# A change to a kernel

A Trainium2 kernel in Tile for eight cores. Each change is traced through the code before it is run; then its result is given, and at the end why.

## The reference

~~~python
import jax, jax.numpy as jnp
from jax import lax
import numpy as np
D_MODEL = 2048
BATCH = 1
SEQ = 512
DEPTH = 1
A_HEAD_DIM = 128
A_WIDTH = D_MODEL // 2
A_HEADS = A_WIDTH // A_HEAD_DIM
A_CHUNK = 64
B_HEAD_DIM = 128
B_WIDTH = D_MODEL // 2
B_HEADS = B_WIDTH // B_HEAD_DIM
Q_BLOCK = 128
D_FF = -(-(8 * D_MODEL) // (3 * 256)) * 256
N_IN = 4 * A_WIDTH + 3 * B_WIDTH + B_HEADS + 2 * D_MODEL
RMS_EPS = 1e-6
kernel_name = "hgrn2_fox_gated_parallel_sandwich_block"
def _in_split_points():
    sizes = [A_WIDTH] * 4 + [B_WIDTH] * 3 + [B_HEADS, D_MODEL, D_MODEL]
    return [int(v) for v in np.cumsum(sizes)[:-1]]
def rms_norm(x, w):
    xf = x.astype(jnp.float32)
    y = xf * lax.rsqrt(jnp.mean(xf * xf, axis=-1, keepdims=True) + RMS_EPS)
    return (y * w.astype(jnp.float32)).astype(x.dtype)
def hgrn2_mixer(q, f_logit, i, g, lb, norm_w):
    B, S, _ = q.shape
    H, D, C = A_HEADS, A_HEAD_DIM, A_CHUNK
    z = f_logit.astype(jnp.float32)
    lb = lb.astype(jnp.float32)
    log_f = jnp.log(lb + (1.0 - lb) * jax.nn.sigmoid(z))
    k = (1.0 - lb) * jax.nn.sigmoid(-z)
    def to_chunks(t):
        return t.astype(jnp.float32).reshape(B, S // C, C, H, D).transpose(1, 0, 3, 2, 4)
    causal = jnp.tril(jnp.ones((C, C), dtype=bool))[None, None, :, :, None]
    def step(state, inp):
        qc, kc, vc, gc = inp
        b = jnp.cumsum(gc, axis=2)
        o_inter = jnp.einsum('bhtk,bhkv->bhtv', qc * jnp.exp(b), state)
        diff = jnp.where(causal, b[:, :, :, None, :] - b[:, :, None, :, :], -jnp.inf)
        scores = jnp.einsum('bhtsk,bhsk->bhts', qc[:, :, :, None, :] * jnp.exp(diff), kc)
        o_intra = jnp.einsum('bhts,bhsv->bhtv', scores, vc)
        b_last = b[:, :, -1:, :]
        k_dec = kc * jnp.exp(b_last - b)
        new_state = jnp.exp(b_last[:, :, 0, :])[..., None] * state + jnp.einsum('bhsk,bhsv->bhkv', k_dec, vc)
        return new_state, o_inter + o_intra
    state0 = jnp.zeros((B, H, D, D), jnp.float32)
    _, o = lax.scan(step, state0, (to_chunks(q), to_chunks(k), to_chunks(i), to_chunks(log_f)))
    o = o.transpose(1, 0, 3, 2, 4).reshape(B, S, H, D)
    o = rms_norm(o, norm_w) * jax.nn.silu(g.astype(jnp.float32).reshape(B, S, H, D))
    return o.reshape(B, S, A_WIDTH).astype(q.dtype)
def fox_mixer(q, k, v, f_logit):
    B, S, _ = q.shape
    H, D, Qb = B_HEADS, B_HEAD_DIM, Q_BLOCK
    n_blk = S // Qb
    qh = q.reshape(B, S, H, D).transpose(0, 2, 1, 3) * (D ** -0.5)
    kh = k.reshape(B, S, H, D).transpose(0, 2, 1, 3)
    vh = v.reshape(B, S, H, D).transpose(0, 2, 1, 3)
    cum = jnp.cumsum(jax.nn.log_sigmoid(f_logit.astype(jnp.float32)), axis=1).transpose(0, 2, 1)
    q_blocks = qh.reshape(B, H, n_blk, Qb, D).transpose(2, 0, 1, 3, 4)
    c_blocks = cum.reshape(B, H, n_blk, Qb).transpose(2, 0, 1, 3)
    pos_k = jnp.arange(S)
    def block(args):
        idx, q_blk, c_blk = args
        pos_q = idx * Qb + jnp.arange(Qb)
        s = jnp.einsum('bhqd,bhkd->bhqk', q_blk, kh).astype(jnp.float32)
        s = s + c_blk[..., None] - cum[:, :, None, :]
        s = jnp.where((pos_q[:, None] >= pos_k[None, :])[None, None], s, -jnp.inf)
        p = jax.nn.softmax(s, axis=-1)
        return jnp.einsum('bhqk,bhkd->bhqd', p.astype(vh.dtype), vh)
    out = lax.map(block, (jnp.arange(n_blk), q_blocks, c_blocks))
    return out.transpose(1, 0, 3, 2, 4).reshape(B, S, B_WIDTH)
def setup_float32(seed: int = 0) -> dict:
    key = jax.random.key(0)
    ks = jax.random.split(key, 14)
    f32 = jnp.float32
    def dense(k, fan_in, fan_out):
        return jax.random.normal(k, (DEPTH, fan_in, fan_out), f32) * fan_in ** -0.5
    def gain(k, n):
        return 1.0 + 0.02 * jax.random.normal(k, (DEPTH, n), f32)
    return {
        "x": jax.random.normal(ks[0], (BATCH, SEQ, D_MODEL), f32),
        "w_in": dense(ks[1], D_MODEL, N_IN),
        "b_fox_f": 0.1 * jax.random.normal(ks[2], (DEPTH, B_HEADS), f32),
        "hgrn_lb_logits": jax.random.normal(ks[3], (DEPTH + 1, A_WIDTH), f32),
        "hgrn_norm_w": gain(ks[4], A_HEAD_DIM),
        "w_up_a": dense(ks[5], A_WIDTH, D_MODEL),
        "w_up_b": dense(ks[6], B_WIDTH, D_MODEL),
        "w_o": dense(ks[7], D_MODEL, D_MODEL),
        "norm_mix_pre": gain(ks[8], D_MODEL),
        "norm_mix_post": gain(ks[9], D_MODEL),
        "norm_ffn_pre": gain(ks[10], D_MODEL),
        "norm_ffn_post": gain(ks[11], D_MODEL),
        "w_ffn_in": dense(ks[12], D_MODEL, 2 * D_FF),
        "w_ffn_down": dense(ks[13], D_FF, D_MODEL),
    }
def reference_float32(x, w_in, b_fox_f, hgrn_lb_logits, hgrn_norm_w, w_up_a, w_up_b, w_o,
              norm_mix_pre, norm_mix_post, norm_ffn_pre, norm_ffn_post, w_ffn_in, w_ffn_down):
    split_points = _in_split_points()
    lb_table = jnp.cumsum(jax.nn.softmax(hgrn_lb_logits.astype(jnp.float32), axis=0), axis=0)
    for l in range(DEPTH):
        h = rms_norm(x, norm_mix_pre[l])
        proj = h @ w_in[l]
        a_q, a_f, a_i, a_g, b_q, b_k, b_v, b_f, g_a, g_b = jnp.split(proj, split_points, axis=-1)
        y_a = hgrn2_mixer(a_q, a_f, a_i, a_g, lb_table[l], hgrn_norm_w[l]) @ w_up_a[l]
        y_b = fox_mixer(b_q, b_k, b_v, b_f + b_fox_f[l]) @ w_up_b[l]
        merged = jax.nn.sigmoid(g_a) * y_a + jax.nn.sigmoid(g_b) * y_b
        x = x + rms_norm(merged @ w_o[l], norm_mix_post[l])
        h = rms_norm(x, norm_ffn_pre[l])
        gate, up = jnp.split(h @ w_ffn_in[l], 2, axis=-1)
        x = x + rms_norm((jax.nn.silu(gate) * up) @ w_ffn_down[l], norm_ffn_post[l])
    return x
_drawn_inputs = setup_float32
def setup_float32(seed=0):
    import zlib
    import numpy as np
    out = dict(_drawn_inputs(seed))
    spreads = {}
    factors = {'b_fox_f': 3.012,
     'hgrn_norm_w': 5.039,
     'norm_mix_post': 3.387,
     'norm_ffn_pre': 3.452,
     'norm_ffn_post': 5.033}
    for name, (base, spread) in spreads.items():
        noise = np.random.default_rng([zlib.crc32(name.encode()), seed]).standard_normal(out[name].shape)
        drawn = base * np.exp(spread * noise) if base else spread * noise
        out[name] = __import__('jax').numpy.asarray(drawn.astype(out[name].dtype))
    for name, factor in factors.items():
        out[name] = (out[name] * factor).astype(out[name].dtype)
    return out
def setup_inputs():
    return {k: jnp.asarray(v).astype(jnp.bfloat16) for k, v in setup_float32(0).items()}
def reference(**inputs):
    out = reference_float32(**{k: v.astype(jnp.float32) for k, v in inputs.items()})
    return jax.tree.map(lambda v: v.astype(jnp.bfloat16), out)
~~~

## The kernel

This version passes the check below. Parts that the changes do not touch are left out, as marked.

~~~python
from contextlib import ExitStack
from concourse import mybir
import concourse.bass as bass
from concourse.masks import make_identity
ALL = ("core_a", "core_b", "hbm")
BF = mybir.dt.bfloat16
F32 = mybir.dt.float32
I32 = mybir.dt.int32
ACT = mybir.ActivationFunctionType
ALU = mybir.AluOpType
AX = mybir.AxisListType
S, D, HD, FF = 512, 2048, 128, 5632
EPS = 1e-6
def input_shard_spec():
    return {
        "b_fox_f": (None, ALL),
        "hgrn_lb_logits": (None, ALL),
        "w_up_a": (None, None, ALL),
        "w_up_b": (None, None, ALL),
        "w_o": (None, None, ALL),
        "w_ffn_down": (None, None, ALL),
        "norm_mix_post": (None, ALL),
        "norm_ffn_pre": (None, ALL),
        "norm_ffn_post": (None, ALL),
    }
def kernel(tc, ins, outs):
# ... lines 27 to 29 left out
    V, A, G, T = nc.vector, nc.scalar, nc.gpsimd, nc.tensor
    with tc.sbuf_pool(name="sb", bufs=1) as sb, tc.psum_pool(name="ps", bufs=1) as ps:
        def st(shape, dt, name, tag=None, bufs=1):
            return sb.tile(shape, dt, name=name, tag=tag or name, bufs=bufs)
        cur = [sb]
        def et(shape, dt, name, tag=None, bufs=1):
            return cur[0].tile(shape, dt, name=name, tag=tag or name, bufs=bufs)
        NB = {"mm": 3, "hx": 2, "fx": 2, "up": 1}
        def pt(tag, name, dt=F32):
            return ps.tile([128, 512 if dt == F32 else 1024], dt, name=name, tag=tag, bufs=NB[tag])
# ... lines 40 to 43 left out
        xs = st([128, 4, D], BF, "xs", tag="B")
        xv = ins["x"][0].rearrange("(c p) d -> p c d", p=128)
        w_in = ins["w_in"][0].rearrange("(k p) n -> p k n", p=128)
        w1 = st([128, 16, 900], BF, "w1", tag="W1")
        w2 = st([128, 16, 512], BF, "w2", tag="W2")
        for c in range(2):
            nc.sync.dma_start(out=xs[:, c], in_=xv[:, c])
        pid = nc.sync.partition_id()
        def wslice(dst, col0, width):
            nc.sync.dma_start(out=dst, in_=w_in[:, :, bass.ds(pid * width + col0, width)])
        wslice(w2[:, :, 0:256], 7176, 256)
        for c in range(2, 4):
            nc.sync.dma_start(out=xs[:, c], in_=xv[:, c])
        wslice(w1[:, :, 0:128], 1024, 128)
        wslice(w1[:, :, 128:256], 0, 128)
        wslice(w1[:, :, 256:384], 2048, 128)
        wslice(w1[:, :, 384:512], 6144, 128)
        wslice(w1[:, :, 512:640], 3072, 128)
        bf_b = st([128, 1], BF, "bf_b")
        with nc.allow_non_contiguous_dma(reason="single gate column"):
            wslice(w1[:, :, 640:641], 7168, 1)
            nc.sync.dma_start(out=bf_b[:], in_=ins["b_fox_f"][0].partition_broadcast(128))
        wslice(w1[:, :, 644:772], 4096, 128)
        wslice(w1[:, :, 772:900], 5120, 128)
        wslice(w2[:, :, 256:512], 9224, 256)
        wu = st([128, 2, 8, 256], BF, "wu")
        wo = st([128, 16, 256], BF, "wo")
        nc.sync.dma_start(out=wu[:, 0], in_=ins["w_up_a"][0].rearrange("(r p) c -> p r c", p=128))
        nc.sync.dma_start(out=wu[:, 1], in_=ins["w_up_b"][0].rearrange("(r p) c -> p r c", p=128))
        wpost = st([128, 256], BF, "wpost")
        wpre = st([128, 256], BF, "wpre")
        wfpost = st([128, 256], BF, "wfpost")
        xo = st([128, 4, 256], BF, "xo")
        with nc.allow_non_contiguous_dma(reason="small vectors"):
            nc.sync.dma_start(out=wpost[:], in_=ins["norm_mix_post"][0].partition_broadcast(128))
            nc.sync.dma_start(out=wpre[:], in_=ins["norm_ffn_pre"][0].partition_broadcast(128))
            nc.sync.dma_start(out=wfpost[:], in_=ins["norm_ffn_post"][0].partition_broadcast(128))
        nc.sync.dma_start(out=xo[:], in_=xv[:, :, bass.ds(pid * 256, 256)])
        wfi = ins["w_ffn_in"][0].rearrange("(k p) n -> p k n", p=128)
        wfk = {}
        held = st([1, 8], BF, "held")
        def gate(src):
            nc.sync.dma_start(out=held[:], in_=src)
        def load_wf(t, k0):
            n_ = t.shape[1]
            for j in range(n_):
                wfk[k0 + j] = t[:, j]
            ks = slice(k0, k0 + n_)
            for lo, n, off in ((0, 704, 0), (768, 640, FF), (704, 64, FF + 640)):
                nc.sync.dma_start(out=t[:, :, lo : lo + n], in_=wfi[:, ks, bass.ds(pid * 704 + off, n)])
        nc.sync.dma_start(out=wo[:], in_=ins["w_o"][0].rearrange("(r p) c -> p r c", p=128))
        ms = ExitStack()
        ms.enter_context(tc.manual_schedule())
        ident = st([128, 128], BF, "ident")
        make_identity(nc, ident[:])
        mhalf = st([128, 4], F32, "mhalf")
        G.memset(mhalf[:], -0.5)
        tri = st([128, 512], BF, "tri")
        negm = st([128, 128], BF, "negm")
        masks = st([128, 6, 32], F32, "masks")
        sD = st([128, 4, 128], BF, "sD")
        tio = st([128, 32], I32, "tio")
        G.iota(tio[:], pattern=[[1, 32]], base=0, channel_multiplier=0)
        pio = st([128, 32], I32, "pio")
        G.iota(pio[:], pattern=[[0, 32]], base=0, channel_multiplier=1)
        G.memset(tri[:], 1.0)
        G.affine_select(out=tri[:], in_=tri[:], pattern=[[1, 512]], compare_op=ALU.is_ge, fill=0.0, base=0, channel_multiplier=-1)
        G.memset(negm[:], 0.0)
        G.affine_select(out=negm[:], in_=negm[:], pattern=[[-1, 128]], compare_op=ALU.is_ge, fill=-1e30, base=0, channel_multiplier=1)
        G.memset(sD[:], 0.0)
        V.tensor_scalar(pio[:], pio[:], 31, None, op0=ALU.bitwise_and)
        xio = st([128, 32], I32, "xio")
        V.tensor_tensor(xio[:], tio[:], pio[:], op=ALU.bitwise_xor)
        gtm = st([128, 32], F32, "gtm")
        V.tensor_tensor(gtm[:], tio[:], pio[:], op=ALU.is_gt)
        for l in range(5):
            tmp = st([128, 32], I32, "mtmp", bufs=2)
            V.tensor_scalar(tmp[:], xio[:], l, None, op0=ALU.arith_shift_right)
            V.scalar_tensor_tensor(masks[:, l], tmp[:], 1.0, gtm[:], op0=ALU.is_equal, op1=ALU.mult)
        V.tensor_scalar(masks[:, 5], xio[:], 0.0, None, op0=ALU.is_equal)
        sspart = st([128, 4, 2], F32, "sspart")
        rx = st([128, 4], F32, "rx")
        xT = st([128, 16, S], BF, "xT", tag="C")
        NA = 1152
        jxs = st([128, 2, D], BF, "jxs", tag="D")
        def norm0(c):
            jA = jxs[:, c % 2]
            A.activation(jA[:, 0:NA], xs[:, c, 0:NA], ACT.Square, accum_out=sspart[:, c, 0:1])
            V.tensor_tensor_reduce(jA[:, NA:D], xs[:, c, NA:D], xs[:, c, NA:D], 1.0, 0.0, ALU.mult, ALU.add, sspart[:, c, 1:2])
            sv = st([128, 1], F32, "sv", tag="sv", bufs=2)
            V.tensor_scalar(sv[:], sspart[:, c, 0:1], sspart[:, c, 1:2], D * EPS, op0=ALU.add, op1=ALU.add)
            G.tensor_tensor(rx[:, c : c + 1], sv[:], mhalf[:, 0:1], op=ALU.pow)
            dg = st([128, 128], BF, "dg", tag="dg", bufs=2)
            G.tensor_scalar(dg[:], ident[:], rx[:, c : c + 1], float(D) ** 0.5, op0=ALU.mult, op1=ALU.mult)
            return dg
        def turn(c, dg):
            for k4 in range(4):
                tp = pt(("mm", "fx", "hx", "up")[k4], "tp")
                for k in range(4):
                    T.matmul(tp[:, k * 128 : k * 128 + 128], xs[:, c, (k4 * 4 + k) * 128 : (k4 * 4 + k + 1) * 128], dg[:], start=True, stop=True)
                tpv = tp[:].rearrange("p (k t) -> p k t", k=4)
                if k4 % 2 == 0 or (k4 == 3 and c % 2 == 1):
                    V.tensor_tensor(xT[:, k4 * 4 : k4 * 4 + 4, c * 128 : c * 128 + 128], tpv, wmp[:, k4 * 4 : k4 * 4 + 4].unsqueeze(2).to_broadcast([128, 4, 128]), op=ALU.mult)
                else:
                    for k in range(4):
                        A.activation(xT[:, k4 * 4 + k, c * 128 : c * 128 + 128], tpv[:, k], ACT.Copy, scale=wmp[:, k4 * 4 + k : k4 * 4 + k + 1])
        dg0 = norm0(0)
        pv = pt("hx", "pv")
        T.matmul(pv[:, 0:19], vecs[:], ident[0:19, 0:19], start=True, stop=True)
        fv = st([128, 19], F32, "fv")
        V.tensor_copy(fv[:], pv[:, 0:19])
# ... lines 155 to 159 left out
        hnw = st([128, 1], F32, "hnw")
        V.tensor_scalar(hnw[:], fv[:, 18:19], 0.5 * float(HD) ** 0.5, None, op0=ALU.mult)
        lbd = st([128, 1], F32, "lbd")
        V.tensor_tensor(lbd[:], fv[:, 16:17], fv[:, 17:18], op=ALU.subtract)
        lbt = st([128, 1], F32, "lbt")
        A.activation(lbt[:], lbd[:], ACT.Tanh, scale=0.5)
        hop = st([128, 1], F32, "hop")
        V.tensor_scalar(hop[:], lbt[:], 0.25, 0.75, op0=ALU.mult, op1=ALU.add)
        hom = st([128, 1], F32, "hom")
        V.tensor_scalar(hom[:], lbt[:], -0.25, 0.25, op0=ALU.mult, op1=ALU.add)
        nhom = st([128, 1], F32, "nhom")
        V.tensor_scalar(nhom[:], hom[:], -1.0, None, op0=ALU.mult)
        bfx = st([128, 1], F32, "bfx")
        dg3 = norm0(3)
        ssxh = st([128, 4], F32, "ssxh")
        V.tensor_tensor(ssxh[:], sspart[:, :, 0], sspart[:, :, 1], op=ALU.add)
        V.tensor_scalar(ssxh[:], ssxh[:], 0.5, None, op0=ALU.mult)
        gs_t = st([128, 2, 2, S], BF, "gs_t")
        og = st([128, 2, 2, 8, 256], BF, "og", tag="D")
# ... lines 179 to 182 left out
        def at(shape, dt, name, tag=None, bufs=1):
            return mb.tile(shape, dt, name=name, tag=tag or name, bufs=bufs)
        h2v = [og[:, 0].rearrange("p i r f -> p (i r f)").rearrange("p (r m f) -> p r m f", r=8, m=2), mg[:, 0]]
        x2 = at([128, 4, 256], F32, "x2")
        with tc.sbuf_pool(name="early", bufs=1) as eb:
            cur[0] = eb
            def hsl(h):
                return slice(256 * h, 256 * h + 256)
            def proj(dst, w, col, h):
                for k in range(16):
                    T.matmul(dst, w[:, k, col : col + 128], xT[:, k, hsl(h)], start=(k == 0), stop=(k == 15))
                    yield
            def gates(h, ab):
                p = pt("mm", "pg")
                pv2 = p[:].rearrange("p (m t) -> p m t", m=2)
                for m in range(2):
                    yield from proj(pv2[:, m], w2, ab * 256 + m * 128, h)
                t_ = at([128, 2, 256], BF, "gth")
                A.activation(t_[:], pv2, ACT.Tanh, scale=0.5)
                V.tensor_scalar(gs_t[:, :, ab, hsl(h)], t_[:], 0.5, 0.5, op0=ALU.mult, op1=ALU.add)
            fTs, qds, K0s, Q0s, ths = {}, {}, {}, {}, {}
            def proj_f(h):
                p = pt("mm", "pf")
                yield from proj(p[:, 0:256], w1, 0, h)
                th = et([128, 256], F32, "th")
                A.activation(th[:], p[:, 0:256], ACT.Tanh, scale=0.5)
                fT = et([128, 256], F32, "fT", bufs=2)
                V.tensor_scalar(fT[:], th[:], hom[:], hop[:], op0=ALU.mult, op1=ALU.add)
                K0 = et([128, 256], BF, f"K0{h}", tag=f"K{h}", bufs=2)
                V.tensor_scalar(K0[:], th[:], nhom[:], hom[:], op0=ALU.mult, op1=ALU.add)
                fTs[h], K0s[h] = fT, K0
            def proj_q(h):
                p = pt("mm", "pq")
                yield from proj(p[:, 0:256], w1, 128, h)
                qd = et([128, 256], BF, "qd", bufs=2)
                A.copy(qd[:], p[:, 0:256])
                Q0 = et([128, 256], BF, f"Q0{h}", tag=f"Q{h}", bufs=2)
                V.tensor_tensor(Q0[:], p[:, 0:256], fTs[h][:], op=ALU.mult)
                qds[h], Q0s[h] = qd, Q0
# ... lines 222 to 224 left out
            def proj_tok(c):
# ... lines 226 to 229 left out
                tg = et([128, 128], F32, "tg", bufs=2)
                A.activation(tg[:], p[:, 256:384], ACT.Tanh, scale=0.5)
                A.copy(vb[:, c], p[:, 128:256])
                if c == 0:
                    V.tensor_copy(bfx[:], bf_b[:])
                V.tensor_scalar(zf[:, c : c + 1], p[:, 384:385], bfx[:], None, op0=ALU.add)
                V.tensor_copy(vi[:, c], p[:, 0:128])
                V.scalar_tensor_tensor(sg[:, c], tg[:], 1.0, p[:, 256:384], op0=ALU.add, op1=ALU.mult)
            def proj_bq(h):
                p = pt("mm", "pbq")
                yield from proj(p[:, 0:256], w1, 644, h)
                A.mul(bq[:, hsl(h)], p[:, 0:256], HD ** -0.5)
            def proj_bk(h):
                p2 = pt("mm", "pbk")
                yield from proj(p2[:, 0:256], w1, 772, h)
                A.copy(bk[:, hsl(h)], p2[:, 0:256])
# ... lines 246 to 248 left out
            def hgrn_levels(h, LV, hook=lambda: None):
# ... lines 250 to 255 left out
                def small(l, kl, ql):
                    for c in range(2):
                        for j in range(4):
                            o = c * 128 + j * 32
                            T.matmul(pdv[32 * j : 32 * j + 32, l, c, :], kl[:, o : o + 32], ql[:, o : o + 32], start=True, stop=True)
                K, Q = [K0s[h]], [Q0s[h]]
                tot = fTs[h]
                small(5, K[0], qds[h])
                for l in range(8):
# ... lines 265 to 277 left out
                    B = 1 << l
                    n2 = 256 // (2 * B)
                    tv = tot[:].rearrange("p (n two) -> p n two", two=2)
                    def halves(t):
                        return t[:].rearrange("p (n two b) -> p n two b", two=2, b=B)
# ... lines 283 to 303 left out
                dsum = et([128, 2, 32], F32, "dsum")
                V.tensor_reduce(dsum[:], dm[:].rearrange("p l c t -> p c t l"), axis=AX.X, op=ALU.add)
                for i in range(2):
                    V.tensor_copy(sD[64 * i : 64 * i + 32, c0, 64 * i + 32 : 64 * i + 64], pm5[64 * i : 64 * i + 32])
# ... lines 308 to 320 left out
            def hgrn_out1(h):
# ... lines 322 to 333 left out
                for c2 in range(2):
                    jk = et([128, 128], BF, "jk", bufs=2)
                    A.activation(jk[:], poa[:, c2 * 128 : c2 * 128 + 128], ACT.Square, accum_out=ssa[:, c2 : c2 + 1])
                V.tensor_scalar(ssa[:], ssa[:], HD * EPS, None, op0=ALU.add)
                ra = et([128, 2], F32, "ra")
                G.tensor_tensor(ra[:], ssa[:], mhalf[:, 0:2], op=ALU.pow)
                oaps[h] = (poa, ra)
            def hgrn_norm(h):
                poa, ra = oaps[h]
                oa = et([128, 2, 128], BF, "oa")
                for c2 in range(2):
                    V.scalar_tensor_tensor(oa[:, c2], poa[:, c2 * 128 : c2 * 128 + 128], ra[:, c2 : c2 + 1], sg[:, 2 * h + c2], op0=ALU.mult, op1=ALU.mult)
                oaps[h] = oa
            def hgrn_out2(h):
                oa = oaps[h]
                tpo = pt("hx", "tpo", BF)
                for c2 in range(2):
                    T.transpose(tpo[:, c2 * 128 : c2 * 128 + 128], oa[:, c2], ident[:])
                oaT = et([128, 256], BF, f"oaT{h}")
                V.tensor_scalar(oaT[:], tpo[:, 0:256], hnw[:], None, op0=ALU.mult)
                oaTs[h] = oaT
            vb = at([128, 4, 128], BF, "vb")
# ... lines 356 to 358 left out
            def fox_tiles():
                if not once:
                    once["cum"] = et([128, S], F32, "cum")
                    once["lfb"] = et([128, 2, 4, 128], BF, "lfb")
                return once["cum"], once["lfb"]
            lzs = {}
            def fox_gate1(h):
                c0 = slice(2 * h, 2 * h + 2)
                az = et([128, 2], F32, "az")
                A.activation(az[:], zf[:, c0], ACT.Abs)
                ez = et([128, 2], F32, "ez")
                A.activation(ez[:], az[:], ACT.Exp, scale=-1.0)
                lz = et([128, 2], F32, "lz")
                A.activation(lz[:], ez[:], ACT.Ln, bias=1.0)
                lzs[h] = lz
            def fox_gate2(h):
                c0 = slice(2 * h, 2 * h + 2)
                lz = lzs[h]
                cum, lfb = fox_tiles()
                lf = et([128, 2], F32, "lf")
                V.scalar_tensor_tensor(lf[:], zf[:, c0], 0.0, lz[:], op0=ALU.min, op1=ALU.subtract)
                lfh = et([128, 2], BF, "lfh")
                V.tensor_copy(lfh[:], lf[:])
                lfl = et([128, 2], F32, "lfl")
                V.tensor_tensor(lfl[:], lf[:], lfh[:], op=ALU.subtract)
                V.tensor_copy(lfb[:, 0, c0], lfh[:].unsqueeze(2).to_broadcast([128, 2, 128]))
                V.tensor_copy(lfb[:, 1, c0], lfl[:].unsqueeze(2).to_broadcast([128, 2, 128]))
            def fox_cum(h):
                cum, lfb = fox_tiles()
                pc = pt("fx", "pc")
                nj = 2 * h + 2
                for j in range(nj):
                    lo = max(0, 128 * j - 256 * h)
                    off = max(0, 256 * h - 128 * j)
                    for e in range(2):
                        T.matmul(pc[:, lo:256], lfb[:, e, j], tri[:, off : off + 256 - lo], start=(j == 0 and e == 0), stop=(j == nj - 1 and e == 1))
                V.tensor_copy(cum[:, hsl(h)], pc[:, 0:256])
            def fox_attn(h, n1, n2, n3):
# ... lines 397 to 400 left out
                for c in range(2 * h, 2 * h + 2):
# ... lines 402 to 406 left out
                    mx = et([128, 1], F32, "mx", bufs=2)
                    V.tensor_tensor_reduce(sc[:, 0:w], pS[:, 0:w], cum[:, 0:w], 1.0, -3.0e38, ALU.subtract, ALU.max, mx[:])
                    nmx = et([128, 1], F32, "nmx", bufs=2)
                    V.tensor_scalar(nmx[:], mx[:], -1.0, None, op0=ALU.mult)
                    pe = et([128, S], BF, "pe", bufs=2)
                    sme = et([128, 1], F32, "sme", bufs=2)
                    A.activation(pe[:, 0:w], sc[:, 0:w], ACT.Exp, bias=nmx[:], accum_out=sme[:])
                    pes.append((pe, sme))
                    fill(n1)
                for c in range(2 * h, 2 * h + 2):
# ... lines 417 to 419 left out
                    V.reciprocal(rsm[:], sme[:])
                    V.tensor_scalar(pe[:, 0:w], pe[:, 0:w], rsm[:], None, op0=ALU.mult)
                fill(n2)
                for c in range(2 * h, 2 * h + 2):
# ... lines 424 to 432 left out
                for j in range(nj):
                    lo = 128 if j == nj - 1 else 0
                    T.matmul(pob[:, lo:256], vb[:, j], pT[:, j, lo:256], start=(j == 0), stop=(j == nj - 1))
                obT = et([128, 256], BF, f"obT{h}")
                A.copy(obT[:], pob[:, 0:256])
# ... lines 438 to 440 left out
            def up_mm(h, m):
                pu = pt(("up", "fx")[m], "pu")
                puv = pu[:].rearrange("p (a t) -> p a t", a=2)
                for a in range(2):
                    for r in range(8):
                        T.matmul(puv[:, a], wu[:, a, r, m * 128 : m * 128 + 128], og[:, h, a, r, :], start=(r == 0), stop=(r == 7))
                        yield
                pus[h, m] = puv
            def up_both(h):
                for m in range(2):
                    yield from up_mm(h, m)
                    up_ev(h, m)
            def up_ev(h, m):
                if m == 0:
                    mTs[h] = at([128, 2, 256], BF, "mT", bufs=2)
                mT, puv = mTs[h], pus[h, m]
                m12 = at([128, 2, 256], F32, "m12")
                V.tensor_tensor(m12[:], puv, gs_t[:, m, :, hsl(h)], op=ALU.mult)
                V.tensor_tensor(mT[:, m], m12[:, 0], m12[:, 1], op=ALU.add)
            def send_m(h, sem):
                inc = cc.remote_dma_broadcast_einops(mg[:, h], mTs[h][:], remote_sem=sem, repeat="R p m f -> S p R m f")
                cc.wait_inc(sem, inc, acquire=[mg[:, h]])
            def out_proj(h, c2):
                if c2 == 0:
# ... lines 465 to 468 left out
                for r in range(8):
                    for m in range(2):
                        T.matmul(po[:, 0:256], mg[:, h, r, m, c2 * 128 : c2 * 128 + 128], wo[:, 2 * r + m, :], start=(r == 0 and m == 0), stop=(r == 7 and m == 1))
                        yield
                j1 = at([128, 256], BF, "j1", tag="jA", bufs=2)
                A.activation(j1[:], po[:, 0:256], ACT.Square, scale=RH, accum_out=part[:, c2, 0:1])
                V.tensor_tensor(x2[:, c], po[:, 0:256], wpost[:], op=ALU.mult)
                j2 = at([128, 256], BF, "j2", tag="jV")
                V.tensor_tensor_reduce(j2[:], x2[:, c], xo[:, c], 1.0, 0.0, ALU.mult, ALU.add, part[:, c2, 1:2])
                j3 = at([128, 256], BF, "j3", tag="jA", bufs=2)
                A.activation(j3[:], x2[:, c], ACT.Square, scale=RH, accum_out=part[:, c2, 2:3])
                V.tensor_scalar(part[:, c2, 0:1], part[:, c2, 0:1], D * EPS / 16, None, op0=ALU.add)
            def send_ar(h, sem):
                inc = cc.remote_dma_broadcast_einops(arG[:, h], parts[h][:].rearrange("p a b -> p (a b)"), remote_sem=sem, repeat="R p f -> S p R f")
                cc.wait_inc(sem, inc, acquire=[arG[:, h]])
            h2Ts = {}
            RH = 0.5 ** 0.5
            r2s = {}
            r1s, sms, h2ss = {}, {}, {}
            def norm2_r1(h):
                sm = at([128, 2, 3], F32, f"sm{h}")
                V.tensor_reduce(sm[:].rearrange("p a b -> p (a b)"), arG[:, h].rearrange("p r f -> p f r"), axis=AX.X, op=ALU.add)
                r1 = at([128, 2], F32, f"r1{h}")
                G.tensor_tensor(r1[:], sm[:, :, 0], mhalf[:, 0:2], op=ALU.pow)
                r1s[h], sms[h] = r1, sm
            def norm2_r2(h):
                sm, r1 = sms[h], r1s[h]
                u1 = at([128, 2], F32, f"u1{h}")
                V.tensor_tensor(u1[:], sm[:, :, 2], r1[:], op=ALU.mult)
                V.tensor_tensor(u1[:], u1[:], sm[:, :, 1], op=ALU.add)
                V.tensor_tensor(u1[:], u1[:], r1[:], op=ALU.mult)
                V.tensor_tensor(u1[:], u1[:], ssxh[:, 2 * h : 2 * h + 2], op=ALU.add)
                V.tensor_scalar(u1[:], u1[:], 0.0, D * EPS / 2, op0=ALU.max, op1=ALU.add)
                r2 = at([128, 2], F32, f"r2{h}")
                G.tensor_tensor(r2[:], u1[:], mhalf[:, 0:2], op=ALU.pow)
                r2s[h] = r2
            def norm2_h(h):
                r1, r2 = r1s[h], r2s[h]
                h2ss[h] = []
                for c2 in range(2):
                    c = 2 * h + c2
                    V.scalar_tensor_tensor(x2[:, c], x2[:, c], r1[:, c2 : c2 + 1], xo[:, c], op0=ALU.mult, op1=ALU.add)
                for c2 in range(2):
                    h2 = at([128, 256], BF, "h2", bufs=2)
                    V.scalar_tensor_tensor(h2[:], x2[:, 2 * h + c2], r2[:, c2 : c2 + 1], wpre[:], op0=ALU.mult, op1=ALU.mult)
                    h2ss[h].append(h2)
# ... lines 515 to 527 left out
            def send_h2(h, sem):
                inc = cc.remote_dma_broadcast_einops(h2v[h], h2Ts[h][:], remote_sem=sem, repeat="R p m f -> S p R m f")
                cc.wait_inc(sem, inc, acquire=[h2v[h]])
            def send_o(h, i, sem):
                t = (oaTs, obTs)[i][h]
                inc = cc.remote_dma_broadcast_einops(og[:, h, i], t[:], remote_sem=sem, repeat="R p f -> S p R f")
                cc.wait_inc(sem, inc, acquire=[og[:, h, i]])
            done = set()
            def stream(*items):
                for name, g in items:
                    yield from g
                    done.add(name)
            dense = [None]
            def fill(n):
                for _ in range(n):
                    if next(dense[0], 0) == 0:
                        return
            def until(name):
                while name not in done:
                    if next(dense[0], 0) == 0:
                        return
            def run(g):
                for _ in g:
                    pass
            def take(g, n):
                for _ in range(n):
                    next(g)
                    yield
            def out_both(h):
                yield from out_proj(h, 0)
                yield from out_proj(h, 1)
# ... lines 559 to 565 left out
            b1 = ExitStack()
            cc = b1.enter_context(tc.collective(replica_groups=groups, shared_outs=[og[:, 0], mg[:, 0], arG[:, 0]], sems=4, stream="a"))
            dense[0] = stream(
                ("ga", gates(1, 0)), ("t0", proj_tok(0)), ("t1", proj_tok(1)), ("bq0", proj_bq(0)), ("b0", proj_bk(0)),
# ... lines 570 to 580 left out
            hgrn_out2(0)
            send_o(0, 0, cc.sems[0])
            fox_gate2(0)
            until("b0")
# ... lines 585 to 587 left out
            fox_attn(0, 5, 10, 5)
            for w_ in (wpost, wpre, wfpost):
                V.tensor_scalar(w_[:], w_[:], 32.0, None, op0=ALU.mult)
            send_o(0, 1, cc.sems[1])
            wf0 = st([128, 4, 1408], BF, "wf0")
            gate(obTs[0][0:1, 0:8])
            load_wf(wf0[:], 0)
            wf1 = st([128, 4, 1408], BF, "wf1")
            load_wf(wf1[:], 4)
            until("q1")
            seen = [0]
            def hook1():
                if "up0" in done and seen[0] < 1:
                    seen[0] += 1
                    if True:
                        send_m(0, cc.sems[2])
                        gate(mTs[0][0:1, 1, 0:8])
                        wf2 = st([128, 6, 1408], BF, "wf2")
                        load_wf(wf2[:], 8)
            fill(6)
            hgrn_levels(1, (4, 4, 4, 9, 4, 4, 5, 5), hook1)
            until("up0")
            while seen[0] < 1:
                hook1()
            until("t3")
            fill(6)
            hgrn_out1(1)
            hgrn_norm(1)
            fox_gate1(1)
            fill(14)
            hgrn_out2(1)
            until("wo")
            fox_gate2(1)
            send_ar(0, cc.sems[3])
            b1.close()
            b2 = ExitStack()
            cc = b2.enter_context(tc.collective(replica_groups=groups, shared_outs=[og[:, 1], mg[:, 1], arG[:, 1], h2v[0], h2v[1]], sems=6, stream="b"))
            send_o(1, 0, cc.sems[0])
            until("bq1")
            norm2_r1(0)
            fox_cum(1)
            norm2_r2(0)
            fill(8)
            norm2_h(0)
            until("b1")
            w1b = st([128, 14400], BF, "w1b", tag="W1")
            load_wf(w1b[:, 0:2816].rearrange("p (k n) -> p k n", k=2), 14)
            fill(3)
            norm2_t(0)
            send_h2(0, cc.sems[1])
            fill(3)
            fox_attn(1, 4, 8, 5)
            send_o(1, 1, cc.sems[2])
            until("g1")
            until("g1")
            until("g1")
        with tc.sbuf_pool(name="late", bufs=1, reuse_waits="tile") as lb:
            cur[0] = lb
            wdA = lb.tile([128, 32, 256], BF, name="wdA", tag="wdA", bufs=1)
            wdB = w1b[:, 11072:14144].rearrange("p (n c) -> p n c", n=12)
            ac0 = st([128, 28, 256], BF, "ac0", tag="C")
            ac1 = st([128, 28, 256], BF, "ac1", tag="W2")
            acm = [og[:, 1].rearrange("p i r f -> p (i r) f"), mg[:, 1].rearrange("p r m f -> p (r m) f")]
            fogt = [w1b[:, 2816 + 4128 * i : 6944 + 4128 * i].rearrange("p (c r f) -> p c r f", c=2, r=8) for i in range(2)]
            x2g = [st([128, 2, 8, 256], BF, "x2g0", tag="wu"), st([128, 2, 8, 256], BF, "x2g1", tag="wo")]
            grp = [(ac0[:, 0:24], acm[0], ac0[:, 24:28]), (ac1[:, 0:24], acm[1], ac1[:, 24:28])]
            def act_tile(h, n):
                if n < 24:
                    return grp[h][0][:, n]
                if n < 40:
                    return grp[h][1][:, n - 24]
                return grp[h][2][:, n - 40]
            sends, flushing = [], [False]
            def send(f):
                if flushing[0]:
                    f()
                else:
                    sends.append(f)
            def ffn(h):
                acts = et([128, 5, 256], BF, f"acts{h}")
                actm = et([64, 256], BF, f"actm{h}")
                def ffn_mm(p, col):
                    for k in range(16):
                        T.matmul(p, wfk[k][:, col : col + 128], h2v[h][:, k // 2, k % 2, :], start=(k == 0), stop=(k == 15))
                        yield
                def glu(dst, gt, up_, n):
                    tuu = at([128, 2, 256], F32, "tuu", tag="m12")
                    tt, uu = tuu[:, 0], tuu[:, 1]
                    A.activation(tt[0:n], gt, ACT.Tanh, scale=0.5)
                    V.scalar_tensor_tensor(uu[0:n], tt[0:n], 1.0, gt, op0=ALU.add, op1=ALU.mult)
                    V.scalar_tensor_tensor(dst, uu[0:n], 0.5, up_, op0=ALU.mult, op1=ALU.mult)
                def send_mixed():
                    sem = cc.sems[4 * h]
                    inc = cc.remote_dma_broadcast_einops(grp[h][2], actm[:], remote_sem=sem, repeat="R (j p) f -> S (R p) j f", sizes={"j": 4})
                    cc.wait_inc(sem, inc, acquire=[grp[h][2]])
                def send_acts(q):
                    def f():
                        lo, hi = ((0, 3), (3, 5))[q]
                        o = grp[h][q]
                        sem = cc.sems[4 * h + 1 + q]
                        inc = cc.remote_dma_broadcast_einops(o.rearrange("p (i r) f -> p i r f", r=8), acts[:, lo:hi], remote_sem=sem, repeat="R p i f -> S p i R f")
                        cc.wait_inc(sem, inc, acquire=[o])
                    return f
                def send_x2():
                    sem = cc.sems[4 * h + 3]
                    x2b = at([128, 2, 256], BF, "x2b", tag="mT", bufs=2)
                    A.copy(x2b[:], x2[:, 2 * h : 2 * h + 2])
                    inc = cc.remote_dma_broadcast_einops(x2g[h][:], x2b[:], remote_sem=sem, repeat="R p c f -> S p c R f")
                    cc.wait_inc(sem, inc, acquire=[x2g[h][:]])
                p = pt("mm", "pgu")
                yield from ffn_mm(p[:, 0:256], 640)
                glu(actm[:], p[0:64, 0:256], p[64:128, 0:256], 64)
                todo = [send_mixed]
                for i in range(5):
                    p = pt("mm", "pgu")
                    yield from ffn_mm(p[:, 0:256], i * 128)
                    for f in todo:
                        send(f)
                    todo = []
                    yield from ffn_mm(p[:, 256:512], 768 + i * 128)
                    glu(acts[:, i], p[:, 0:256], p[:, 256:512], 128)
                    todo += {0: [], 1: [], 2: [send_acts(0)], 3: [send_x2], 4: [send_acts(1)]}[i]
                left[h] = todo
            left = {}
            dense[0] = stream(("A", ffn(0)))
            fill(18)
            run(up_both(1))
            fill(8)
            send_m(1, cc.sems[3])
            fill(30)
            run(out_both(1))
            fill(12)
            send_ar(1, cc.sems[4])
            fill(24)
            norm2_r1(1)
            norm2_r2(1)
            norm2_h(1)
            fill(26)
            norm2_t(1)
            fill(4)
            send_h2(1, cc.sems[5])
            b2.close()
            gate(h2Ts[1][0:1, 0, 0:8])
            wdv = ins["w_ffn_down"][0].rearrange("(r q) c -> r q c", r=8)
            wd5 = wdA[:].rearrange("p (i r) c -> p i r c", r=8)
            for r in range(8):
                nc.sync.dma_start(out=wdB[16 * r : 16 * r + 16, 8:12, :], in_=wdv[r, 640:704].rearrange("(j p) c -> p j c", p=16))
            for r in range(8):
                nc.sync.dma_start(out=wd5[:, :, r, :], in_=wdv[r, 0:512].rearrange("(i p) c -> p i c", p=128))
            nc.sync.dma_start(out=wdB[:, 0:8, :], in_=wdv[:, 512:640].rearrange("r p c -> p r c"))
            with tc.collective(replica_groups=groups, shared_outs=[ac0[:], ac1[:], acm[0], acm[1], x2g[0][:], x2g[1][:], fogt[0], fogt[1]], sems=12, stream="c") as cc:
                for f in sends:
                    f()
                flushing[0] = True
                until("A")
                dense[0] = stream(("B", ffn(1)))
                fill(6)
                for f in left[0]:
                    f()
                until("B")
                yot = [st([128, 2, 8, 256], BF, f"yo{i}", tag=f"wf{i}") for i in range(2)]
                yts = st([128, 4, 4, 256], BF, "yts", tag="wf2")
                ov = out[0].rearrange("(c p) d -> c p d", p=128)
                def tail1(c, pdn):
                    j4 = et([128, 256], BF, "j4", bufs=2)
                    fw = et([128, 258], BF, "fw", bufs=2)
                    fp = et([128, 1], F32, "fp", bufs=2)
                    A.activation(j4[:], pdn[:, 0:256], ACT.Square, scale=RH, accum_out=fp[:])
                    V.tensor_copy(fw[:, 256:257], fp[:])
                    V.tensor_tensor(fw[:, 0:256], pdn[:, 0:256], wfpost[:], op=ALU.mult)
                    V.scalar_tensor_tensor(fw[:, 257:258], fp[:], D * EPS / 16, fw[:, 256:257], op0=ALU.add, op1=ALU.subtract)
                    fg = fogt[c // 2][:, c % 2]
                    inc = cc.remote_dma_broadcast_einops(fg, fw[:], remote_sem=cc.sems[8 + c], repeat="R p f -> S p R f")
                    cc.wait_inc(cc.sems[8 + c], inc, acquire=[fg])
                def tail2(c):
                    h, c2 = c // 2, c % 2
                    fg, xg, yo, yt = fogt[h][:, c2], x2g[h][:, c2], yot[h][:, c2], yts[:, c]
                    fs = et([128, 1], F32, "fs", bufs=2)
                    V.tensor_reduce(fs[:], fg[:, :, 256:258], axis=AX.XY, op=ALU.add)
                    rf = et([128, 1], F32, "rf", bufs=2)
                    G.tensor_tensor(rf[:], fs[:], mhalf[:, 0:1], op=ALU.pow)
                    A.activation(yt[:, 0:2], fg[:, 2:4, 0:256], ACT.Copy, scale=rf[:])
                    A.activation(yt[:, 2:4], fg[:, 6:8, 0:256], ACT.Copy, scale=rf[:])
                    V.scalar_tensor_tensor(yo[:, 0:2], fg[:, 0:2, 0:256], rf[:], xg[:, 0:2], op0=ALU.mult, op1=ALU.add)
                    V.tensor_tensor(yo[:, 2:4], yt[:, 0:2], xg[:, 2:4], op=ALU.add)
                    nc.sync.dma_start(out=ov[c, :, 0:1024], in_=yo[:, 0:4].rearrange("p r f -> p (r f)"))
                    V.scalar_tensor_tensor(yo[:, 4:6], fg[:, 4:6, 0:256], rf[:], xg[:, 4:6], op0=ALU.mult, op1=ALU.add)
                    V.tensor_tensor(yo[:, 6:8], yt[:, 2:4], xg[:, 6:8], op=ALU.add)
                    nc.scalar.dma_start(out=ov[c, :, 1024:2048], in_=yo[:, 4:8].rearrange("p r f -> p (r f)"))
                for c in range(4):
                    h, c2 = c // 2, c % 2
                    pdn = pt("mm", "pdn")
                    order = [*range(40, 44), *range(0, 40)]
                    for i, n in enumerate(order):
                        T.matmul(pdn[:, 0:256], act_tile(h, n)[:, c2 * 128 : c2 * 128 + 128], (wdA[:, n] if n < 32 else wdB[:, n - 32]), start=(i == 0), stop=(i == 43))
                        if c == 0 and i == 5:
                            for f in left[1]:
                                f()
                        if 0 < c < 3 and i == 30:
                            tail2(c - 1)
                    tail1(c, pdn)
                tail2(2)
                tail2(3)
        mid.close()
        ms.close()
~~~

## The check

Each version is built for the chip and then run in the instruction-level simulator with its race detector on. The run must end, and the outputs must be finite and agree with the reference within bounds. A version can fail by a data race, a semaphore race, a deadlock, NaN or inf, wrong values, a read of memory that it has not written, or a refusal by the build. The simulator fills memory that was never written with NaN and refuses most reads of bytes that still belong to an earlier tile. Tile gives a tile its slot at its first write; tiles of one tag take their slots in the order in which the code first writes them, while other ready work may be reordered; a deadlock over slots is found when the kernel is built.

## Change 1, to the kernel above

~~~diff
--- before.py
+++ after.py
@@ -96,6 +96,8 @@
         ms.enter_context(tc.manual_schedule())
         ident = st([128, 128], BF, "ident")
         make_identity(nc, ident[:])
+        ones8 = st([128, 8], F32, "ones8")
+        G.memset(ones8[:], 1.0)
         mhalf = st([128, 4], F32, "mhalf")
         G.memset(mhalf[:], -0.5)
         tri = st([128, 512], BF, "tri")
@@ -751,29 +753,36 @@
                 def tail1(c, pdn):
                     j4 = et([128, 256], BF, "j4", bufs=2)
                     fw = et([128, 258], BF, "fw", bufs=2)
-                    fp = et([128, 1], F32, "fp", bufs=2)
-                    A.activation(j4[:], pdn[:, 0:256], ACT.Square, scale=RH, accum_out=fp[:])
-                    V.tensor_copy(fw[:, 256:257], fp[:])
+                    A.activation(j4[:], pdn[:, 0:256], ACT.Square, scale=RH, accum_out=fw[:, 256:258].bitcast(F32))
                     V.tensor_tensor(fw[:, 0:256], pdn[:, 0:256], wfpost[:], op=ALU.mult)
-                    V.scalar_tensor_tensor(fw[:, 257:258], fp[:], D * EPS / 16, fw[:, 256:257], op0=ALU.add, op1=ALU.subtract)
                     fg = fogt[c // 2][:, c % 2]
                     inc = cc.remote_dma_broadcast_einops(fg, fw[:], remote_sem=cc.sems[8 + c], repeat="R p f -> S p R f")
                     cc.wait_inc(cc.sems[8 + c], inc, acquire=[fg])
+                rfs = {}
+                def tail_r(c):
+                    fg = fogt[c // 2][:, c % 2]
+                    fs = et([128, 1], F32, "fs", bufs=2)
+                    js = et([128, 8], F32, "js", bufs=2)
+                    V.tensor_tensor_reduce(js[:], fg[:, :, 256:258].bitcast(F32)[:, :, 0], ones8[:], 1.0, D * EPS / 2, ALU.mult, ALU.add, fs[:])
+                    rf = et([128, 1], F32, "rf", bufs=2)
+                    G.tensor_tensor(rf[:], fs[:], mhalf[:, 0:1], op=ALU.pow)
+                    rfs[c] = rf
                 def tail2(c):
                     h, c2 = c // 2, c % 2
-                    fg, xg, yo, yt = fogt[h][:, c2], x2g[h][:, c2], yot[h][:, c2], yts[:, c]
-                    fs = et([128, 1], F32, "fs", bufs=2)
-                    V.tensor_reduce(fs[:], fg[:, :, 256:258], axis=AX.XY, op=ALU.add)
-                    rf = et([128, 1], F32, "rf", bufs=2)
-                    G.tensor_tensor(rf[:], fs[:], mhalf[:, 0:1], op=ALU.pow)
-                    A.activation(yt[:, 0:2], fg[:, 2:4, 0:256], ACT.Copy, scale=rf[:])
-                    A.activation(yt[:, 2:4], fg[:, 6:8, 0:256], ACT.Copy, scale=rf[:])
+                    fg, xg, yo, yt, rf = fogt[h][:, c2], x2g[h][:, c2], yot[h][:, c2], yts[:, c], rfs[c]
+                    def store(q, lo, hi):
+                        q.dma_start(out=ov[c, :, 256 * lo : 256 * hi], in_=yo[:, lo:hi].rearrange("p r f -> p (r f)"))
+                    G.tensor_scalar(yo[:, 2], fg[:, 2, 0:256], rf[:], None, op0=ALU.mult)
+                    G.tensor_tensor(yo[:, 2], yo[:, 2], xg[:, 2], op=ALU.add)
+                    A.activation(yt[:, 0:2], fg[:, 3:5, 0:256], ACT.Copy, scale=rf[:])
+                    A.activation(yt[:, 2:4], fg[:, 5:7, 0:256], ACT.Copy, scale=rf[:])
                     V.scalar_tensor_tensor(yo[:, 0:2], fg[:, 0:2, 0:256], rf[:], xg[:, 0:2], op0=ALU.mult, op1=ALU.add)
-                    V.tensor_tensor(yo[:, 2:4], yt[:, 0:2], xg[:, 2:4], op=ALU.add)
-                    nc.sync.dma_start(out=ov[c, :, 0:1024], in_=yo[:, 0:4].rearrange("p r f -> p (r f)"))
-                    V.scalar_tensor_tensor(yo[:, 4:6], fg[:, 4:6, 0:256], rf[:], xg[:, 4:6], op0=ALU.mult, op1=ALU.add)
-                    V.tensor_tensor(yo[:, 6:8], yt[:, 2:4], xg[:, 6:8], op=ALU.add)
-                    nc.scalar.dma_start(out=ov[c, :, 1024:2048], in_=yo[:, 4:8].rearrange("p r f -> p (r f)"))
+                    store(nc.sync, 0, 2)
+                    V.tensor_tensor(yo[:, 3:5], yt[:, 0:2], xg[:, 3:5], op=ALU.add)
+                    V.scalar_tensor_tensor(yo[:, 7], fg[:, 7, 0:256], rf[:], xg[:, 7], op0=ALU.mult, op1=ALU.add)
+                    store(nc.scalar, 2, 5)
+                    V.tensor_tensor(yo[:, 5:7], yt[:, 2:4], xg[:, 5:7], op=ALU.add)
+                    store(nc.sync, 5, 8)
                 for c in range(4):
                     h, c2 = c // 2, c % 2
                     pdn = pt("mm", "pdn")
@@ -783,10 +792,13 @@
                         if c == 0 and i == 5:
                             for f in left[1]:
                                 f()
+                        if c and i == 28:
+                            tail_r(c - 1)
                         if 0 < c < 3 and i == 30:
                             tail2(c - 1)
                     tail1(c, pdn)
                 tail2(2)
+                tail_r(3)
                 tail2(3)
         mid.close()
         ms.close()
~~~

### Trace

1. The hunks in order.
 - Setup: new `ones8`, [128, 8] F32, 32 bytes a partition in `sb`, written by `G.memset(ones8[:], 1.0)`.
 - `tail1`: `fp`, the bf16 copy and the residual line go. `accum_out` becomes `fw[:, 256:258].bitcast(F32)`. Send and wait are kept.
 - `tail_r`, new: `fs`, `js` ([128, 8] F32, two buffers) and `rf`, which goes into `rfs[c]`. A `tensor_tensor_reduce` replaces the `tensor_reduce`.
 - `tail2`: takes `rf` from `rfs[c]`. The eight blocks of 256 columns are redistributed over G, A and V, and three stores replace two.
 - Main loop: `tail_r(c - 1)` at i == 28 for c = 1, 2, 3, and `tail_r(3)` between `tail2(2)` and `tail2(3)`.

2. Is the F32 accumulator view legal? `fw` is [128, 258] BF, so columns 256:258 are bytes 512 to 515 of the row. 512 is a multiple of 4, and the view is [128, 1] F32. The Trainium skill (SBUF) requires an operand to start at a multiple of its element size. Slots are padded to 32 bytes, so the slot base is aligned. ScalarE writes SBUF, and the accumulator computes in fp32. Legal.

3. Is all of `fw` written before it is sent? The activation writes bytes 512:516. `V.tensor_tensor(fw[:, 0:256], ...)` writes bytes 0:512. Together they make 516, the whole row. The two writers use disjoint bytes of `fw`, so their writes to it need no order between themselves. The send reads `fw[:]` after both by the tracked dependencies. `fw` has two buffers: `tail1(2)` reuses the slot of `tail1(0)`, whose reader is the earlier send. No new slot pressure.

4. Is the receiving view aligned? `fogt[i]` starts at element 2816 + 4128·i of `w1b`, so 2816 and 6944. Its layout is c = 2, r = 8, f = 258, since 2·8·258 = 4128. The element offset of the statistic is base + 2064·c2 + 258·r + 256.
 For i = 0, c2 = 0, r = 0 it is 3072, byte 6144. For r = 1 it is 3330, byte 6660. For i = 1, c2 = 1, r = 7 it is 6944 + 2064 + 1806 + 256 = 11070, byte 22140, with last element 11071. `wdB` begins at 11072, so it is not touched.
 All three byte offsets are multiples of 4, and the step of 258 BF elements is 129 F32 elements. `.bitcast(F32)[:, :, 0]` turns [128, 8, 2] BF into [128, 8, 1] F32 and then [128, 8], the shape of `ones8` and `js`.

5. Does the transfer keep the F32 bits? Source and destination of the broadcast are both BF, so nothing is cast. The Trainium skill (DMA) describes the plain operation as a memcpy, so the two halfwords arrive in their order.
 The low halfword of an F32, seen as bf16, can have an all-ones exponent. Can that give a NaN on the way? The later arithmetic reads of `fg` as BF stop at column 256 (`0:256`). The only read of 256:258 is the F32 view. No compute instruction therefore interprets the halfword as bf16. Whether the simulator inspects the values of a plain copy by dtype is not shown. This stays a risk rather than a shown fault.

6. Is the sum the same? Before, core r sent hi = bf16(fp) and lo = fp + D·EPS/16 − hi, and the reduction gave Σfp + 8·D·EPS/16 = Σfp + D·EPS/2. Now the reduction takes `1.0, D * EPS / 2, ALU.mult, ALU.add`.
 Is the fifth argument a start value of the reduction or a per-element addend? In `fox_attn` the same position holds −3.0e38 with `ALU.max`, and in `norm0` it holds 0.0 with `ALU.add`. A per-element addend of −3.0e38 would destroy the scores, so it is the start value. The result is Σfp·1.0 + 0.001024, equal to the old one. `RH` squared is 0.5, so the power −0.5 gives sqrt(2/D)/rms, and `wfpost` scaled by 32 = sqrt(2048/2) matches.

7. Is `ones8` ready? G writes it at setup in `sb` under its own tag with one buffer. No other tile uses the tag, so it lives to the end. V reads it first in `tail_r(0)`, ordered by Tile's dependency.

8. Does each tail find its `rf`? c = 1: `tail_r(0)` at 28, `tail2(0)` at 30. c = 2: `tail_r(1)`, `tail2(1)`. c = 3: `tail_r(2)` at 28, no `tail2` inside because of `0 < c < 3`. After the loop: `tail1(3)` has already run, then `tail2(2)`, `tail_r(3)`, `tail2(3)`. Every key exists before use.
 Slots: `rf` for c = 2 takes that of c = 0, whose readers were issued in `tail2(0)`. `rf` for c = 3 takes that of c = 1, read in `tail2(1)`. `fs` and `js` are consumed within `tail_r`. No wait points forward.

9. Could moving `tail_r(2)` ahead of `tail1(3)` deadlock the cores? V waits there for `fogt[1][:, 0]` from all eight cores, semaphore 10. Each core sends that block in `tail1(2)`, at the end of c = 2, before its own `tail_r(2)`. What precedes `tail1(2)` waits only on `tail1(0)` and `tail1(1)` blocks. By induction every send comes before every wait that needs it, including when G's `pow` stands ahead of a later send. `tail_r(3)` follows `tail1(3)`. No cycle. Semaphores 8 to 11 keep one send and one `wait_inc` each, so no wait gains a second source.

10. Is each of the eight output blocks written once, with the right neighbours? V: 0:2. G: 2. A then V: `yt[:, 0:2]` from `fg` 3:5 into `yo` 3:5, and `yt[:, 2:4]` from 5:7 into 5:7. V: 7. Stores are 0:2, 2:5 and 5:8, columns 0–511, 512–1279 and 1280–2047. Each store follows its writers in code: block 2 by G and 3:5 by V precede the second, 7 and 5:7 precede the third. The second store therefore waits on G and V, the third on V.

11. Are the G instructions legal? Their operands `yo`, `fg`, `xg` and `rf` are all in SBUF; the Trainium skill (GPSIMD) bars PSUM. A per-partition scalar on G already appears in `norm0`. The in-place second instruction reads what the first wrote on the same partitions, hence on the same Q7 cores, with Tile's tracked dependency as well. The first product is rounded to BF, as `yt` is on the A path.

12. `yot[0]` now has G as its first writer, and that write claims the `wf0` slot. The last readers of `wf0` are the FFN matmuls, finished in code by `until("B")`, and Tile makes the writer wait for the release. `yot[1]` is first written in `tail2(2)`; `yts` is still first written by A. Space: `ones8` adds 32 bytes, `js` adds 64, and two `fp` slots go with their padding. Small growth.

13. Weighing. Alignment, coverage, sums, slots, cross-core order and stores all close. The riskiest new access is the F32 read of `fg[:, :, 256:258].bitcast(F32)`, closed by the 4-byte offsets of step 4 and by `acquire=[fg]`, which covers those bytes. What remains is how a check on finiteness treats a copied low halfword. The forecast is a pass.

Verdict before the run: it passes the check (chance of passing: 75 in 100).

### Result

The version produced NaN or inf.

~~~text
concourse.bass_interp.WorkerFailure: Worker process crashed during simulation: 3 (exit code 1), 6 (exit code 1), 7 (exit code 1)
Worker 3 raised bass_rust.NonfiniteError: fw_2006 has 1 nan elements, 0.0030281007751937986%
(The other workers' errors are in this exception's `raised`, and on stderr.)
~~~

## Trying a fix

Step 5 names this as a risk. The message's 1 nan in `fw_2006` is 1 of 128·258 = 33024 BF elements: a low halfword of the F32 sum in `fw[:, 256:258]`, read as bf16 by send of `fw[:]`. Both ends need F32 views, whose exponents come from finite high halfwords.

~~~diff
--- before.py
+++ after.py
@@ -757,5 +757,5 @@
                     V.tensor_tensor(fw[:, 0:256], pdn[:, 0:256], wfpost[:], op=ALU.mult)
                     fg = fogt[c // 2][:, c % 2]
-                    inc = cc.remote_dma_broadcast_einops(fg, fw[:], remote_sem=cc.sems[8 + c], repeat="R p f -> S p R f")
+                    inc = cc.remote_dma_broadcast_einops(fg.bitcast(F32), fw[:].bitcast(F32), remote_sem=cc.sems[8 + c], repeat="R p f -> S p R f")
                     cc.wait_inc(cc.sems[8 + c], inc, acquire=[fg])
                 rfs = {}
~~~

The send now moves 129 F32 words per row. Each of the first 128 takes its exponent from a finite odd-column bf16 product, and the last is the finite sum. Offsets and steps are even in BF elements, and the bytes, slots and semaphore are unchanged. The new risk is a finiteness test that follows the tile's dtype rather than the view's, at `fw` or at `w1b`. A pass is more likely than not. Chance of passing: 77 in 100.

The patched version passed the check.

The run confirms that `fw[:].bitcast(F32)` sent to `fg.bitcast(F32)` passes this check; the patched version was not run on a chip. Offsets, bytes and arithmetic stay as the change made them, so the patch only quiets the check. It keeps the whole change and adds no order. "Both ends need F32 views" was not tested end by end, though ends of unequal dtype would ask for a cast.

## Why change 1 failed

The rule is the check's own: NaN or inf fails a version, and the runs show a sent operand judged under the dtype of its view. Before the change, columns 256 and 257 each held a bf16 number written by V, the rounded sum and its residual, both finite.

Only the simulator's check objects. As step 5 says, the plain transfer is a memcpy, and the failing kernel's compute reads the statistic only as F32, so the copied bits would be used correctly on a chip.

The trace in hindsight. Step 5 fell short. It asked the right question, "Can that give a NaN on the way?", and named the all-ones exponent. Its sentence "No compute instruction therefore interprets the halfword as bf16" is true but does not cover the send, which the step left open as "a risk rather than a shown fault". The printed call `remote_dma_broadcast_einops(fg, fw[:], ...)` passes a BF operand, and the patched version passed once that call alone was changed to F32 views.

The odds were never estimated. For roughly uniform low bits, 1 in 256 halfwords is non-finite. Each core makes 128 per `tail1` call, 512 over four calls, so about two on each core and sixteen on eight cores. A hit was close to certain if the send is inspected, so 75 rested on the send not being inspected. Step 13 named the F32 read of `fg` as riskiest and left the send as a remainder.

Step 9's "waits only on `tail1(0)` and `tail1(1)` blocks" is too narrow, since the matmuls of c = 2 also read the h = 1 activations that the peers send. Those sends come earlier in the code and the change leaves them alone, so its conclusion stands. Step 6's "equal to the old one" leaves out that the old residual was rounded to bf16 when it was written to `fw[:, 257:258]`; the new sum is the same only up to that rounding, which has no part in the failure. Steps 2, 3 and 4 hold: the accumulator view, the 516 bytes of a row and the receiving offsets are sound.

To carry over. When F32 bits are packed into a bf16 tile that is sent through a DMA, check the dtype of the send's operand: in this simulator the low halfwords can count as bf16 NaN or inf. Multiply the 1-in-256 chance by the number of values sent before calling it a small risk.
